# A change to a kernel

A Trainium2 kernel in raw Bass. Each change is traced through the code before it is run; then its result is given, and at the end why.

## The inputs

From the reference program:

~~~python
D_MODEL = 1024
BATCH = 1
SEQ = 128
DEPTH = 2
DEC_BATCH = 1
DEC_SEQ = 512
PAST_LEN = 128
GRID_W = 64
GLA_HEADS = 4
GLA_DK = 128
GLA_DV = 256
GLA_LOWRANK = 16
GLA_TAU = 16.0
GLA_CHUNK = 64
FNET_GROUPS = 4
FNET_DG = 128
PEER_HEADS = 8
PEER_NKEYS = 128
PEER_DQ = 256
PEER_TOPK = 16
PEER_EXPERTS = PEER_NKEYS * PEER_NKEYS
PEER_BLOCK = 128
ROPE_THETA = 10000.0
EPS = 1e-6
QK_W = GLA_HEADS * GLA_DK
V_W = GLA_HEADS * GLA_DV
F_W = FNET_GROUPS * FNET_DG
IN_W = 2 * QK_W + 2 * V_W + 2 * GLA_LOWRANK + F_W + 2 * D_MODEL
kernel_name = "hybrid_gla_fnet_peer_diffusion_step"
_drawn_inputs = setup_inputs
def setup_inputs(seed: int = 0) -> dict:
    key = jax.random.key(seed)
    ks = jax.random.split(key, 24)
    f32 = jnp.float32
    nrm = lambda k, shape, s: jax.random.normal(k, shape, f32) * s
    D = D_MODEL
    return {
        "x_prompt": nrm(ks[0], (BATCH, SEQ, D), 1.0),
        "x_sample": nrm(ks[1], (DEC_BATCH, DEC_SEQ, D), 1.0),
        "state_gla": nrm(ks[2], (DEC_BATCH, DEPTH, 2, GLA_HEADS, GLA_DK, GLA_DV), 2.0),
        "c": nrm(ks[3], (DEC_BATCH, D), 1.0),
        "c_ctx": nrm(ks[4], (D,), 1.0),
        "w_mod": nrm(ks[5], (DEPTH, D, 6 * D), 0.5 * D ** -0.5),
        "b_mod": nrm(ks[6], (DEPTH, 6 * D), 0.02),
        "norm1": 1.0 + nrm(ks[7], (DEPTH, D), 0.02),
        "w_in": nrm(ks[8], (DEPTH, D, IN_W), D ** -0.5),
        "w_af": nrm(ks[9], (DEPTH, GLA_LOWRANK, QK_W), GLA_LOWRANK ** -0.5),
        "b_af": nrm(ks[10], (DEPTH, QK_W), 0.1),
        "w_ab": nrm(ks[11], (DEPTH, GLA_LOWRANK, QK_W), GLA_LOWRANK ** -0.5),
        "b_ab": nrm(ks[12], (DEPTH, QK_W), 0.1),
        "gla_norm": 1.0 + nrm(ks[13], (DEPTH, V_W), 0.02),
        "w_gla_out": nrm(ks[14], (DEPTH, V_W, D), V_W ** -0.5),
        "w_four_out": nrm(ks[15], (DEPTH, F_W, D), F_W ** -0.5),
        "w_out": nrm(ks[16], (DEPTH, D, D), D ** -0.5),
        "norm2": 1.0 + nrm(ks[17], (DEPTH, D), 0.02),
        "w_query": nrm(ks[18], (DEPTH, D, PEER_HEADS * PEER_DQ), D ** -0.5),
        "sub_keys": nrm(ks[19], (DEPTH, PEER_HEADS, 2, PEER_NKEYS, PEER_DQ // 2), (PEER_DQ // 2) ** -0.5),
        "expert_u": nrm(ks[20], (DEPTH, PEER_EXPERTS, D), D ** -0.5),
        "expert_v": nrm(ks[21], (DEPTH, PEER_EXPERTS, D), 1.0),
        "final_norm": 1.0 + nrm(ks[22], (D,), 0.02),
    }
def setup_inputs(seed=0):
    import zlib
    import numpy as np
    out = dict(_drawn_inputs(seed))
    spreads = {}
    factors = {'state_gla': 2.973, 'gla_norm': 3.782, 'final_norm': 2.822}
    for name, (base, spread) in spreads.items():
        noise = np.random.default_rng([zlib.crc32(name.encode()), seed]).standard_normal(out[name].shape)
        drawn = base * np.exp(spread * noise) if base else spread * noise
        out[name] = __import__('jax').numpy.asarray(drawn.astype(out[name].dtype))
    for name, factor in factors.items():
        out[name] = (out[name] * factor).astype(out[name].dtype)
    return out
~~~

## The kernel

This version passes the check below. Parts that the changes do not touch are left out, as marked.

~~~python
from contextlib import ExitStack
import concourse.bass as bass
import numpy as np
from concourse import mybir
F32 = mybir.dt.float32
F32R = mybir.dt.float32r
U32 = mybir.dt.uint32
ALU = mybir.AluOpType
ACT = mybir.ActivationFunctionType
AX_X = mybir.AxisListType.X
P = 128
D = 1024
KC = D // P
DEPTH = 2
TP, TS = 128, 512
T = TP + TS
NT = T // P
GRID_W = 64
HEADS, DV = 4, 256
# ... lines 20 to 25 left out
PH = 8
NKEYS = 128
TOPK = 16
WIDE, NARROW = 4, 4
NWIDE = WIDE * TOPK
NCAND = NWIDE + (TOPK - WIDE) * NARROW
# ... lines 32 to 39 stand in the diff
Q0, K0, V0 = 0, QK_W, 2 * QK_W
R0 = V0 + V_W
# ... lines 42 to 44 left out
ZF0 = ZG0 + D
C_ID, C_IOTA, C_ROT, C_COS, C_SIN = 0, 128, 256, 384, 896
C_MF, C_MB, C_RESET, C_CDSD = 1408, 1536, 1664, 2304
C_W = 2560
START = 32
SLOTS = 6
WCOLS = 256
MOD_B = 6 * D // (SLOTS * WCOLS)
OUT_SLOTS = [4, 5, 0, 1]
# ... lines 54 to 61 stand in the diff
    rot = np.zeros((128, 128))
    for base in (0, 64):
# ... lines 64 to 91 left out
def build(nc, x_prompt, x_sample, state_gla, c, c_ctx, w_mod, b_mod, norm1, w_in, w_af, b_af, w_ab, b_ab,
# ... lines 93 to 97 left out
    def place(name, shape, dt=F32, at=None):
        n = int(np.prod(shape[1:])) * 4
        off = cursor[0] if at is None else at[0]
        t = nc.alloc_sbuf_tensor_at(name, shape, dt, offset=off)
        nxt = (off + n + 31) & ~31
        if at is None:
            cursor[0] = nxt
        else:
            at[0] = nxt
        return t
    cst_at = cursor[0]
    cst = place("cst", [P, C_W])
    xT = place("xT", [P, KC, T])
    hL = place("hL", [P, KC, T], F32R, at=[cursor[0]])
    hT = place("hT", [P, KC, T])
# ... lines 113 to 115 left out
    lbase = place("lbase", [P, 1])
# ... lines 117 to 121 left out
    modT = place("modT", [P, 48, 2])
# ... lines 123 to 150 left out
    ring0 = nc.sbuf_usable_end - SLOTS * KC * WCOLS * 4 & ~31
# ... lines 152 to 157 left out
    slot = [place(f"slot{i}", [P, KC, WCOLS], at=rg) for i in range(SLOTS - 1)] + [last_slot]
# ... lines 159 to 175 left out
        n, at = (KC if i < 3 else GROUPS), ring0 + (i + 1) * KC * WCOLS * 4
# ... lines 177 to 182 left out
    for i, number in enumerate(OUT_SLOTS):
        at = ring0 + (number + 1) % SLOTS * KC * WCOLS * 4
        oraw.append(place(f"oraw{i}", [P, KC, P], at=[at]))
        owL.append(place(f"owL{i}", [P, KC, P], F32R, at=[at]))
        owH.append(place(f"owH{i}", [P, KC, P], F32R, at=[at + KC * P * 4]))
    sg.append(place("sg0", [P, T], at=[ring0 + 4 * KC * WCOLS * 4 + 2 * GROUPS * P * 4]))
# ... lines 189 to 223 stand in the diff
    ident = cst[:, C_ID:C_ID + 128]
    rotT = cst[:, C_ROT:C_ROT + 128]
    iota = cst[:, C_IOTA:C_IOTA + 128]
    cos, sin = cst[:, C_COS:C_COS + TS], cst[:, C_SIN:C_SIN + TS]
    mask = [cst[:, C_MF:C_MF + 128].bitcast(U32), cst[:, C_MB:C_MB + 128].bitcast(U32)]
    reset = cst[:, C_RESET:C_RESET + T]
    cdsd = cst[:, C_CDSD:C_CDSD + 256]
    with ExitStack() as ctx:
        pair = [ctx.enter_context(nc.psum_tensor(f"pair{i}", [P, D], F32)) for i in range(4)]
        ps = [pair[i // 2][:, (i % 2) * 512:(i % 2 + 1) * 512] for i in range(8)]
        semaphores = []
        def sem(name):
            semaphores.append(ctx.enter_context(nc.semaphore(name)))
            return semaphores[-1]
        def pool_load(name):
            return ctx.enter_context(nc.semaphore(name))
# ... lines 240 to 246 stand in the diff
        s_set = sem("constants_set")
# ... lines 248 to 261 left out
        s_zm, s_ym, s_ze, s_mg, s_out, s_x1 = (sem("z_mm"), sem("y_mm"), sem("z_exp"), sem("merged"), sem("out_mm"),
# ... lines 263 to 267 left out
        s_ms, s_owh, s_owl = sem("merged_split"), sem("w_out_high"), sem("w_out_low")
# ... lines 269 to 276 stand in the diff
                                            sem("diagonals_ready"))
        s_pv, s_on2, s_ot, s_xu, s_x2 = (sem("v_rows_added"), sem("expert_out_copied"), sem("expert_out_turned"),
# ... lines 279 to 281 left out
        s_mr, s_mt, s_scf = sem("mod_row_copied"), sem("mod_turned"), sem("scores_used")
        s_passed = sem("waits_passed")
        def hold(eng, semaphore, value):
            eng.wait_ge(semaphore, value)
            eng.sem_inc(s_passed, 1)
        for n, semaphore in enumerate(semaphores):
# ... lines 288 to 290 left out
        ZC, OC = KC, KC
        def wcols_at(w, l, c0):
            return w[l][:, bass.ds(c0, WCOLS)].rearrange("(c p) n -> p c n", p=P)
# ... lines 294 to 296 left out
        def _(sp):
# ... lines 298 to 300 left out
            sp.dma_start(xnat[:, 1:NT, :], x_sample[0].rearrange("(t p) d -> p t d", p=P)).then_inc(s_x, 16)
# ... lines 302 to 308 stand in the diff
                        sp.dma_start(slot[s][:, :, :], wcols_at(w_mod, l, b * (SLOTS * WCOLS) + s * WCOLS)).then_inc(s_slot[s], 16)
                hold(sp, s_mod, l * (MOD_B * SLOTS) + MOD_B * SLOTS + START)
                with sp.Fori(0, HEADS) as h:
                    it = l * HEADS + h
                    hold(sp, s_qk, it + START)
                    sp.dma_start(slot[0][:, :, 0:P], w_in[l][:, bass.ds(h * P + Q0, P)].rearrange("(c p) n -> p c n", p=P)).then_inc(s_slot[0], 16)
                    sp.dma_start(slot[0][:, :, P:2 * P], w_in[l][:, bass.ds(h * P + K0, P)].rearrange("(c p) n -> p c n", p=P)).then_inc(s_slot[0], 16)
                    hold(sp, s_vm, it + START)
                    sp.dma_start(slot[1][:, :, :], wcols_at(w_in, l, h * DV + V0)).then_inc(s_slot[1], 16)
                    hold(sp, s_rm, it + START)
                    sp.dma_start(slot[2][:, :, :], wcols_at(w_in, l, h * DV + R0)).then_inc(s_slot[2], 16)
                    hold(sp, s_um, it + START)
                    sp.dma_start(slot[3][:, :, 0:P], w_in[l][:, bass.ds(h * P + U0, P)].rearrange("(c p) n -> p c n", p=P)).then_inc(s_slot[3], 16)
# ... lines 322 to 326 left out
                with sp.Fori(0, ZC) as z:
                    n = l * ZC + z
                    for i in range(4):
                        hold(sp, s_part[i], n + START)
                        w, c0 = ((w_in, ZG0), (w_in, ZF0), (w_gla_out, 0), (w_four_out, 0))[i]
                        sp.dma_start(wraw[i][:, :, :], w[l][:, bass.ds(z * P + c0, P)].rearrange("(c p) n -> p c n", p=P)).then_inc(s_slot[i], 16)
                hold(sp, s_f1, (l + 1) * (2 * NT) + START)
                for chunk in range(OC):
                    i = chunk % 4
                    if chunk >= 4:
                        hold(sp, s_out, l * OC + (chunk - 3) + START)
# ... lines 338 to 347 stand in the diff
            hold(sp, s_y, 32 + START)
        @block.gpsimd
        def _(pool):
# ... lines 351 to 353 left out
            with pool.Fori(0, DEPTH) as l:
# ... lines 355 to 364 left out
                with pool.Fori(0, HEADS) as h:
                    it = l * HEADS + h
                    hold(pool, s_gate, it + START)
                    pool.dma_start(wab[0:LOWRANK, 0, :], w_af[l][:, bass.ds(h * P, P)]).then_inc(s_wab, 16)
                    pool.dma_start(wab[LOWRANK:2 * LOWRANK, 1, :], w_ab[l][:, bass.ds(h * P, P)]).then_inc(s_wab, 16)
                    hold(pool, s_om, it * 3 + START)
# ... lines 371 to 418 stand in the diff
                return pe.matmul(out, lhsT, rhs, start=first, stop=last)
            def both(big, small, lhsT, rhs, first, last):
                mm(big, lhsT, rhs[:, TP:T], first, last)
                return mm(small, lhsT, rhs[:, 0:TP], first, last)
            HALF = T // 2
            halves = [slice(0, HALF), slice(HALF, T)]
# ... lines 425 to 439 left out
            pe.transpose(ps[7][:, 0:24], rows0[:, :], ident[0:24, 0:24]).then_inc(s_rowsT, 1)
# ... lines 441 to 452 left out
            with pe.Fori(0, DEPTH) as l:
# ... lines 454 to 497 left out
                def head(h, more):
# ... lines 499 to 530 left out
                    for d in range(2):
                        for t in range(NT):
                            dst = ps[5][:, d * P:(d + 1) * P] if t == 0 else ps[4 + 2 * d][:, (t - 1) * P:t * P]
                            tt = slice(t * P, (t + 1) * P)
# ... lines 535 to 547 left out
                    for t in range(NT):
                        bank, at = 4 + t // 2, (t % 2) * DV
# ... lines 550 to 599 left out
                with pe.Fori(0, ZC) as z:
                    n = l * ZC + z
                    for i in range(4):
# ... lines 603 to 605 left out
                        elif i == 2:
                            pe.wait_ge(s_mg, n + START)
# ... lines 608 to 615 left out
                for chunk in range(OC):
                    i = chunk % 4
                    pe.wait_ge(s_owl, l * OC + chunk + 1 + START)
                    if chunk >= 4:
                        pe.wait_ge(s_x1, l * OC + (chunk - 3) + START)
                    for k in range(KC):
                        if chunk == 0 and k == 0:
                            pe.wait_ge(s_ze, l * ZC + ZC + START)
# ... lines 624 to 626 left out
                        last = three(2 * i, owH[i][:, k, :], owL[i][:, k, :], mH[:, k, :], mL[:, k, :], k == 0, k == KC - 1)
# ... lines 628 to 692 stand in the diff
            for t in range(NT):
# ... lines 694 to 702 left out
        def _(act):
            def af(out, in_, fn, **kw):
                return nc.scalar.activation(out, in_, fn, **kw)
# ... lines 706 to 711 left out
            def squares(before, chunk_ready=None, after_chunk=None):
                for k in range(KC):
                    if chunk_ready is not None:
                        act.wait_ge(chunk_ready[0], chunk_ready[1] + k + 1 + START)
                    af(hT[:, k, :], xT[:, k, :], ACT.Square).then_inc(s_sq, 1)
# ... lines 717 to 725 left out
            with act.Fori(0, DEPTH) as l:
# ... lines 727 to 804 left out
                def gates(z, more):
# ... lines 806 to 809 left out
                    act.wait_ge(s_mg, n + START)
# ... lines 811 to 828 left out
                gates(ZC - 1, False)
                def high_out(chunk):
                    if chunk < OC:
                        i = chunk % 4
                        act.wait_ge(s_slot[OUT_SLOTS[i]], 16 * (fills_before(OUT_SLOTS[i], l) + OUT_FILLS[i] + chunk // 4 + 1) + START)
                        af(owH[i][:, :, :], oraw[i][:, :, :], ACT.Copy).then_inc(s_owh, 1)
# ... lines 835 to 871 stand in the diff
                        act.wait_ge(s_pv, l * (NT * PICKS) + (n - 1) * GS + START)
# ... lines 873 to 881 stand in the diff
        def _(dve):
            v = nc.vector
            tt, ts, stt = v.tensor_tensor, v.tensor_scalar, v.scalar_tensor_tensor
            def normalise(which):
                for k in which:
                    tt(hT[:, k, :], xT[:, k, :], rs[:, :], ALU.mult)
# ... lines 888 to 907 left out
            for i in range(2 * NT):
                dve.wait_ge(s_xt, i + 1 + START)
                t, j = i // 2, i % 2
                v.tensor_copy(xT[:, 4 * j:4 * j + 4, t * P:(t + 1) * P], ps[j][:, :].rearrange("p (a n) -> p a n", a=4)).then_inc(s_xc, 1)
# ... lines 912 to 920 left out
            with dve.Fori(0, DEPTH) as l:
# ... lines 922 to 1035 left out
                def merge(z, more):
# ... lines 1037 to 1056 left out
                    tt(mT[:, bass.ds(z, 1), :].rearrange("p a n -> p (a n)"), sg[0][:, :], sg[1][:, :], ALU.add).then_inc(s_mg, 1)
# ... lines 1058 to 1069 left out
                tt(mL[:, KC - 1, :], mT[:, KC - 1, :], mH[:, KC - 1, :].bitcast(F32), ALU.subtract).then_inc(s_ms, 1)
                for chunk in range(2, 4):
                    low_out(chunk)
                for chunk in range(OC):
                    dve.wait_ge(s_out, l * OC + chunk + 1 + START)
                    bank = 2 * (chunk % 4)
                    for a, lo, hi in ((0, 0, TP), (1, TP, T // 2), (1, T // 2, T)):
                        part = ps[bank][:, lo:hi] if hi <= T // 2 else ps[bank + 1][:, 0:T // 2]
                        last = stt(xT[:, chunk, lo:hi], part, modT[:, 16 + chunk, a:a + 1], xT[:, chunk, lo:hi], ALU.mult, ALU.add)
                    last.then_inc(s_x1, 1)
# ... lines 1080 to 1130 stand in the diff
                    dve.drain()
                    for s in range(2):
# ... lines 1133 to 1197 stand in the diff
            for i in range(2 * NT):
                dve.wait_ge(s_yt, i + 1 + START)
                t, j = i // 2, i % 2
                v.tensor_copy(ynat[:, t, j * 512:(j + 1) * 512], ps[4 + j][:, :]).then_inc(s_yc, 1)
def fills_before(s, l):
    return l * FILLS[s]
# ... lines 1204 to 1233 left out
~~~

## The check

Each version is built for the chip and then run in the instruction-level simulator with its race detector on. The run must end, and the outputs must be finite and agree with the reference within bounds. A version can fail by a data race, a semaphore race, a deadlock, NaN or inf, wrong values, a read of memory that it has not written, or a refusal by the build. The simulator fills memory that was never written with NaN and refuses most reads of bytes that still belong to an earlier tile.

## Change 1, to the kernel above

~~~diff
--- before.py
+++ after.py
@@ -32,8 +32,12 @@
 EXPERTS = NKEYS * NKEYS
 PICKS = PH * TOPK
 GS = 8
+HALF_G = PICKS // (2 * GS)
 NG = PICKS // GS
-U_RING, V_RING = 16, 16
+U_RING, V_RING = 8, 8
+HH = PH // 2
+UNITS = 2 * NT
+Q_GROUPS = {0: 0, 1: 1, 3: 2, 4: 3, 6: 4, 8: 5, 10: 6, 11: 7}
 EPS = 1e-6
 ROPE_THETA = 10000.0
 LOWEST = -3.0e38
@@ -54,8 +58,9 @@
 HEAD_FILLS = MOD_B
 MERGE_FILLS = [HEAD_FILLS + 2 * HEADS] + 3 * [HEAD_FILLS + HEADS]
 OUT_FILLS = [MOD_B, MOD_B, MERGE_FILLS[0] + KC, MERGE_FILLS[1] + KC]
-QUERY_FILLS = OUT_FILLS[2] + 2
-FILLS = [QUERY_FILLS + PH, OUT_FILLS[3] + 2, MERGE_FILLS[2] + KC, MERGE_FILLS[3] + KC, MOD_B + 2, MOD_B + 2]
+QUERY_SLOTS = [2, 3]
+QUERY_FILLS = [MERGE_FILLS[i] + KC for i in QUERY_SLOTS]
+FILLS = [OUT_FILLS[2] + 2, OUT_FILLS[3] + 2, QUERY_FILLS[0] + PH, QUERY_FILLS[1] + PH, MOD_B + 2, MOD_B + 2]
 def constants():
     c = np.zeros((P, C_W), np.float32)
     c[:, C_ID:C_ID + 128] = np.eye(128)
@@ -189,35 +194,38 @@
     sg.append(place("sg1", [P, T], at=[uT_at]))
     assert uT_at + T * 4 <= ring0
     p = [base]
-    wsel = place("wsel", [P, 3, NT, P], at=p)
+    wts = place("wts", [P, NT, P], at=p)
     idx = place("idx", [P, NT, P], U32, at=p)
-    pq = [p[0]]
-    qryT = place("qryT", [P, 2, T], at=pq)
-    skey = place("skey", [P, 2, P], at=pq)
-    skT = place("skT", [P, 2, P], at=pq)
-    sc = place("sc", [P, NT, 2, P], at=pq)
-    top = place("top", [P, NT, 2, TOPK], at=pq)
-    ti = place("ti", [P, NT, 2, TOPK], U32, at=pq)
-    tif = place("tif", [P, 2, NT, TOPK], at=pq)
-    cand = place("cand", [P, NT, NCAND], at=pq)
-    best = place("best", [P, NT, TOPK], at=pq)
-    sel = place("sel", [P, NT, TOPK], U32, at=pq)
-    parts_int = place("parts_int", [P, 4, NT, TOPK], U32, at=pq)
-    parts = place("parts", [P, 4, NT, TOPK], at=pq)
-    place_no = place("place_no", [P, NT, TOPK], at=pq)
-    step = place("step", [P, 2, NT, TOPK], at=pq)
-    rank_ab = place("rank_ab", [P, 2, NT, TOPK], at=pq)
-    hot = place("hot", [P, 2, NT, TOPK, TOPK], at=pq)
-    bsum = place("bsum", [P, NT], at=pq)
-    assert pq[0] <= ring0
+    sc = place("sc", [P, HH, 2, P], at=p)
+    hot = place("hot", [P, HH, TOPK, TOPK], at=p)
+    top = place("top", [P, HH, 2, TOPK], at=p)
+    ti = place("ti", [P, HH, 2, TOPK], U32, at=p)
+    tif = place("tif", [P, 2, HH, TOPK], at=p)
+    cand = place("cand", [P, HH, NCAND], at=p)
+    best = place("best", [P, HH, TOPK], at=p)
+    sel = place("sel", [P, HH, TOPK], U32, at=p)
+    parts_int = place("parts_int", [P, 4, HH, TOPK], U32, at=p)
+    parts = place("parts", [P, 4, HH, TOPK], at=p)
+    place_no = place("place_no", [P, HH, TOPK], at=p)
+    step = place("step", [P, 2, HH, TOPK], at=p)
+    rank_ab = place("rank_ab", [P, 2, HH, TOPK], at=p)
+    keyf = place("keyf", [P, 2, HH, TOPK], at=p)
+    bsum = place("bsum", [P, HH], at=p)
+    skey = [place(f"skey{i}", [P, 2, P], at=p) for i in range(2)]
+    skT = place("skT", [P, 2 * PH, P], at=p)
+    qp = [p[0]]
+    qryP = place("qryP", [P, 2 * PH, TP], at=qp)
+    qryL = place("qryL", [P, 2 * PH, TS], at=p)
     e = [p[0]]
     ubuf = [place(f"ubuf{i}", [P, D], at=e) for i in range(U_RING)]
     vbuf = [place(f"vbuf{i}", [P, D], at=e) for i in range(V_RING)]
-    diag = [place(f"diag{i}", [P, GS, P], at=e) for i in range(2)]
     araw = [place(f"araw{i}", [P, GS], at=e) for i in range(2)]
     gel = [place(f"gel{i}", [P, GS], at=e) for i in range(2)]
     coef = [place(f"coef{i}", [P, GS], at=e) for i in range(2)]
-    onat = place("onat", [P, D], at=e)
+    assert e[0] <= ring0 + 3 * KC * WCOLS * 4, (e[0], ring0)
+    onat = place("onat", [P, D], at=[ring0 + 3 * KC * WCOLS * 4])
+    e = [ring0 + 5 * KC * WCOLS * 4]
+    diag = [place(f"diag{i}", [P, GS, P], at=e) for i in range(2)]
     assert e[0] <= nc.sbuf_usable_end, (e[0], nc.sbuf_usable_end)
     xnat = place("xnat", [P, NT, D], at=[base])
     ynat = place("ynat", [P, NT, D], at=[base])
@@ -240,7 +248,7 @@
         s_const, s_x, s_rows = sem("const_loaded"), sem("x_loaded"), pool_load("rows_loaded")
         s_slot = [sem(f"slot{i}_loaded") for i in range(SLOTS)]
         s_wlr, s_wab, s_init, s_table = pool_load("wlr_loaded"), pool_load("wab_loaded"), pool_load("states_loaded"), sem("table_loaded")
-        s_skey = pool_load("subkeys_loaded")
+        s_skey = [pool_load(f"subkeys{i}_loaded") for i in range(2)]
         s_gu = [pool_load(f"u_rows{i}_gathered") for i in range(U_RING)]
         s_gv = [pool_load(f"v_rows{i}_gathered") for i in range(V_RING)]
         s_new, s_y = sem("new_state_stored"), sem("y_stored")
@@ -269,8 +277,7 @@
         s_hms, s_os, s_fs = sem("mixer_h_split"), sem("o_split"), sem("fourier_split")
         s_qm, s_qc, s_kt, s_ktc, s_sm, s_sc = (sem("query_mm"), sem("query_copied"), sem("keys_turned"),
                                               sem("keys_copied"), sem("score_mm"), sem("scores_copied"))
-        s_eq, s_key = sem("rank_onehots"), sem("keys_resolved")
-        s_d, s_e, s_sel = sem("best_minus_max"), sem("best_exp"), sem("slots_chosen")
+        s_d, s_e = sem("best_minus_max"), sem("best_exp")
         s_tab = sem("tables_loaded")
         s_idx = sem("experts_chosen")
         s_xn, s_dot, s_gel, s_coef, s_diag = (sem("x_natural"), sem("dots_done"), sem("gelu_done"), sem("coef_ready"),
@@ -302,7 +309,7 @@
             with sp.Fori(0, DEPTH) as l:
                 hold(sp, s_x2, l * KC + START)
                 hold(sp, s_out, l * OC + START)
-                hold(sp, s_qm, l * PH + START)
+                hold(sp, s_qm, l * (2 * PH) + START)
                 with sp.Fori(0, MOD_B) as b:
                     for s in range(SLOTS):
                         hold(sp, s_mod, l * (MOD_B * SLOTS) + b * SLOTS + START)
@@ -338,10 +345,12 @@
                     elif i >= 2:
                         hold(sp, s_part[i - 2], l * ZC + ZC + START)
                     sp.dma_start(oraw[i][:, :, :], w_out[l][:, chunk * P:(chunk + 1) * P].rearrange("(c p) n -> p c n", p=P)).then_inc(s_slot[OUT_SLOTS[i]], 16)
-                hold(sp, s_out, l * OC + (OC - 1) + START)
-                with sp.Fori(0, PH) as h:
-                    hold(sp, s_qm, l * PH + h + START)
-                    sp.dma_start(slot[0][:, :, :], wcols_at(w_query, l, h * WCOLS)).then_inc(s_slot[0], 16)
+                hold(sp, s_mg, l * ZC + ZC + START)
+                for i in range(2 * PH):
+                    if i >= 2:
+                        hold(sp, s_qm, l * (2 * PH) + i - 1 + START)
+                    s = QUERY_SLOTS[i % 2]
+                    sp.dma_start(slot[s][:, :, :], wcols_at(w_query, l, (i % PH) * WCOLS)).then_inc(s_slot[s], 16)
             hold(sp, s_yc, NT * 2 + START)
             sp.dma_start(y_prompt[0], ynat[:, 0, :]).then_inc(s_y, 16)
             sp.dma_start(y_sample[0].rearrange("(t p) d -> p t d", p=P), ynat[:, 1:NT, :]).then_inc(s_y, 16)
@@ -371,48 +380,28 @@
                     for d in range(2):
                         pool.dma_start(hist[:, d, 3, :], state_gla[0, l, d, h]).then_inc(s_init, 16)
                 hold(pool, s_x1, l * OC + OC + START)
-                def load_keys(h):
-                    hold(pool, s_kt, l * PH + h + START)
-                    pool.dma_start(skey[:, :, :], sub_keys[l, h].rearrange("s k d -> k s d")).then_inc(s_skey, 16)
-                def resolve(h, sides):
-                    hold(pool, s_eq, l * PH + h + 1 + START)
-                    flat = hot[:, 0:sides, :, :, :].rearrange("p s t k a -> p (s t) k a")
-                    keys = tif[:, 0:sides, :, :].rearrange("p s t a -> p (s t) a")
-                    nc.gpsimd.tensor_tensor(flat, flat, keys.unsqueeze(2).to_broadcast([P, sides * NT, TOPK, TOPK]), ALU.mult)
-                    n = TOPK // 2
-                    while n > 1:
-                        pool.drain()
-                        nc.gpsimd.tensor_tensor(flat[:, :, :, 0:n], flat[:, :, :, 0:n], flat[:, :, :, n:2 * n], ALU.add)
-                        n //= 2
-                    pool.drain()
-                    nc.gpsimd.tensor_tensor(wsel[:, 1:1 + sides, :, bass.ds(h * TOPK, TOPK)], hot[:, 0:sides, :, :, 0],
-                                            hot[:, 0:sides, :, :, 1],
-                                            ALU.add).then_inc(s_key, 1)
-                load_keys(0)
-                with pool.Fori(0, PH - 1) as h:
-                    load_keys(h + 1)
-                    resolve(h, 2)
-                resolve(PH - 1, 1)
-                hold(pool, s_idx, l + 1 + START)
-                def gather_u(n, j):
-                    at = n * GS + j
-                    if j == 0 and n >= U_RING // GS:
-                        hold(pool, s_dot, l * (NT * NG) + n - U_RING // GS + 1 + START)
+                for h in range(PH):
+                    if h >= 2:
+                        hold(pool, s_kt, l * PH + h - 1 + START)
+                    pool.dma_start(skey[h % 2][:, :, :], sub_keys[l, h].rearrange("s k d -> k s d")).then_inc(s_skey[h % 2], 16)
+                def gather_u(at):
+                    if at % (PICKS // 2) == 0:
+                        hold(pool, s_idx, l * UNITS + at // (PICKS // 2) + 1 + START)
+                    if at >= U_RING and at % 2 == 0:
+                        hold(pool, s_dot, l * (NT * PICKS) + at - U_RING + 2 + START)
                     pool.indirect_dma_start(ubuf[at % U_RING][:, :], None, u_rows, bass.IndirectOffsetOnAxis(
                         ap=idx[:, at // PICKS, at % PICKS:at % PICKS + 1], axis=0)).then_inc(s_gu[at % U_RING], 16)
-                def gather_v(n, j):
-                    at = n * GS + j
-                    if at >= V_RING:
-                        hold(pool, s_pv, l * (NT * PICKS) + at - V_RING + 1 + START)
+                def gather_v(at):
+                    if at >= V_RING and at % 2 == 0:
+                        hold(pool, s_pv, l * (NT * PICKS) + at - V_RING + 2 + START)
                     pool.indirect_dma_start(vbuf[at % V_RING][:, :], None, v_rows, bass.IndirectOffsetOnAxis(
                         ap=idx[:, at // PICKS, at % PICKS:at % PICKS + 1], axis=0)).then_inc(s_gv[at % V_RING], 16)
-                for j in range(GS):
-                    gather_u(0, j)
-                for n in range(NT * NG):
-                    for j in range(GS):
-                        if n + 1 < NT * NG:
-                            gather_u(n + 1, j)
-                        gather_v(n, j)
+                for at in range(GS):
+                    gather_u(at)
+                for at in range(NT * PICKS):
+                    if at + GS < NT * PICKS:
+                        gather_u(at + GS)
+                    gather_v(at)
         @block.tensor
         def _(pe):
             def mm(out, lhsT, rhs, first, last):
@@ -628,65 +617,96 @@
                     last.then_inc(s_out, 1)
                 pe.wait_ge(s_x1, l * OC + OC + START)
                 sum_squares(2 * l + 1)
-                def queries(h, it, first=False):
-                    pe.wait_ge(s_slot[0], 16 * (fills_before(0, l) + QUERY_FILLS) + 16 * h + 16 + START)
-                    pe.wait_ge(s_qc, it + START)
+                def query_weights(i):
+                    s = QUERY_SLOTS[i % 2]
+                    pe.wait_ge(s_slot[s], 16 * (fills_before(s, l) + QUERY_FILLS[i % 2] + i // 2 + 1) + START)
+                    return slot[s]
+                def context_queries(h):
+                    w = query_weights(h)
+                    if h >= 2:
+                        pe.wait_ge(s_ktc, l * PH + h - 1 + START)
+                    bank = ps[6 + h % 2]
+                    pe.wait_ge(s_skey[h % 2], 16 * (l * (PH // 2) + h // 2 + 1))
+                    for j in range(2):
+                        last = pe.transpose(bank[:, (2 + j) * P:(3 + j) * P], skey[h % 2][:, j, :], ident)
+                    last.then_inc(s_kt, 1)
                     for j in range(2):
                         for k in range(KC):
-                            if first and j == 0:
+                            if h == 0 and j == 0:
                                 pe.wait_ge(s_h, l * (2 * KC) + KC + k + 1 + START)
-                            last = both(ps[2 * j][:, :], ps[2 * j + 1][:, 0:TP], slot[0][:, k, j * P:(j + 1) * P],
-                                        hT[:, k, :], k == 0, k == KC - 1)
+                            last = mm(bank[:, j * P:(j + 1) * P], w[:, k, j * P:(j + 1) * P], hT[:, k, 0:TP], k == 0, k == KC - 1)
                     last.then_inc(s_qm, 1)
-                    pe.wait_ge(s_skey, 16 * it + 16)
-                    pe.wait_ge(s_ktc, it + START)
+                def latent_queries(h):
+                    w = query_weights(PH + h)
+                    pe.wait_ge(s_qc, l * (2 * PH) + PH + h + START)
+                    if h == 0:
+                        pe.wait_ge(s_ktc, l * PH + PH + START)
                     for j in range(2):
-                        last = pe.transpose(ps[7][:, j * P:(j + 1) * P], skey[:, j, :], ident)
-                    last.then_inc(s_kt, 1)
-                def scores(it):
-                    pe.wait_ge(s_ktc, it + 1 + START)
-                    pe.wait_ge(s_qc, it + 1 + START)
-                    pe.wait_ge(s_sc, it + START)
-                    for t in range(NT):
-                        for j in range(2):
-                            at = (t % 2) * 256 + j * P
-                            last = mm(ps[4 + t // 2][:, at:at + P], qryT[:, j, t * P:(t + 1) * P], skT[:, j, :], True, True)
+                        for k in range(KC):
+                            last = mm(ps[6 + j][:, :], w[:, k, j * P:(j + 1) * P], hT[:, k, TP:T], k == 0, k == KC - 1)
+                    last.then_inc(s_qm, 1)
+                def score(h, t):
+                    for j in range(2):
+                        q = qryP[:, 2 * h + j, :] if t == 0 else qryL[:, 2 * h + j, (t - 1) * P:t * P]
+                        at = (h % HH) * 2 * P + j * P
+                        last = mm(pair[2][:, at:at + P], q, skT[:, 2 * h + j, :], True, True)
+                    return last
+                def context_scores(h):
+                    pe.wait_ge(s_qc, l * (2 * PH) + h + 1 + START)
+                    pe.wait_ge(s_ktc, l * PH + h + 1 + START)
+                    if h == HH:
+                        pe.wait_ge(s_sc, l * UNITS + 1 + START)
+                    last = score(h, 0)
+                    if h % HH == HH - 1:
+                        last.then_inc(s_sm, 1)
+                def latent_scores(u):
+                    pe.wait_ge(s_sc, l * UNITS + u + START)
+                    pe.wait_ge(s_qc, l * (2 * PH) + PH + (u % 2 + 1) * HH + START)
+                    for h in range((u % 2) * HH, (u % 2 + 1) * HH):
+                        last = score(h, u // 2)
                     last.then_inc(s_sm, 1)
-                queries(0, l * PH, first=True)
-                with pe.Fori(0, PH - 1) as h:
-                    scores(l * PH + h)
-                    queries(h + 1, l * PH + h + 1)
-                scores(l * PH + PH - 1)
-                pe.wait_ge(s_sc, l * PH + PH + START)
                 def turn_x(t):
-                    if t >= 2:
-                        pe.wait_ge(s_dot, l * (NT * NG) + (t - 1) * NG + START)
+                    if t >= 1:
+                        pe.wait_ge(s_dot, l * (NT * PICKS) + t * PICKS + START)
                     for k in range(KC):
-                        last = pe.transpose(pair[t % 2][:, k * P:(k + 1) * P], hT[:, k, t * P:(t + 1) * P], ident)
+                        last = pe.transpose(pair[0][:, k * P:(k + 1) * P], hT[:, k, t * P:(t + 1) * P], ident)
                     last.then_inc(s_xn, 1)
                 def turn_out(t):
                     pe.wait_ge(s_on2, l * NT + t + 1 + START)
+                    if t == 0:
+                        pe.wait_ge(s_qc, l * (2 * PH) + 2 * PH + START)
+                    else:
+                        pe.wait_ge(s_xu, l * (NT - 1) + t + START)
                     for k in range(KC):
-                        last = pe.transpose(pair[2 + t % 2][:, k * P:(k + 1) * P], onat[:, k * P:(k + 1) * P], ident)
+                        last = pe.transpose(pair[3][:, k * P:(k + 1) * P], onat[:, k * P:(k + 1) * P], ident)
                     last.then_inc(s_ot, 1)
-                turn_x(0)
-                turn_x(1)
+                for h in range(PH):
+                    context_queries(h)
+                    if h == 0:
+                        turn_x(0)
+                    else:
+                        context_scores(h - 1)
+                context_scores(PH - 1)
                 for n in range(NT * NG):
                     t, g = n // NG, n % NG
-                    if g == 0 and t >= 2:
-                        pe.wait_ge(s_xu, l * (NT - 1) + t - 1 + START)
+                    if g == 0 and t >= 1:
+                        pe.wait_ge(s_on2, l * NT + t + START)
                     pe.wait_ge(s_diag, l * (NT * NG) + n + 1 + START)
                     for j in range(GS):
                         at = n * GS + j
                         pe.wait_ge(s_gv[at % V_RING], gathered(V_RING, l, at))
                         for q in range(2):
-                            last = mm(pair[2 + t % 2][:, q * 512:(q + 1) * 512], diag[n % 2][:, j, :],
+                            last = mm(pair[1][:, q * 512:(q + 1) * 512], diag[n % 2][:, j, :],
                                       vbuf[at % V_RING][:, q * 512:(q + 1) * 512], at % PICKS == 0, at % PICKS == PICKS - 1)
                         last.then_inc(s_pv, 1)
-                    if g == 3 and t >= 1:
+                    if n in Q_GROUPS:
+                        latent_queries(Q_GROUPS[n])
+                    if n % HALF_G == 5 and n // HALF_G + 2 < UNITS:
+                        latent_scores(n // HALF_G + 2)
+                    if g == NG - 2 and t < NT - 1:
+                        turn_x(t + 1)
+                    if g == 1 and t >= 1:
                         turn_out(t - 1)
-                    if g == 9 and 1 <= t < NT - 1:
-                        turn_x(t + 1)
                 turn_out(NT - 1)
                 sum_squares(2 * l + 2)
             pe.wait_ge(s_h, (2 * DEPTH + 1) * KC + START)
@@ -835,37 +855,36 @@
                 for chunk in range(4):
                     high_out(chunk)
                 squares(2 * l + 1, (s_x1, l * OC), lambda k: high_out(k + 4))
-                def query_copies(it):
-                    act.wait_ge(s_qm, it + 1 + START)
-                    act.wait_ge(s_sm, it + START)
-                    for j in range(2):
-                        af(qryT[:, j, TP:T], ps[2 * j][:, :], ACT.Copy)
-                        last = af(qryT[:, j, 0:TP], ps[2 * j + 1][:, 0:TP], ACT.Copy)
-                    last.then_inc(s_qc, 1)
-                    act.wait_ge(s_kt, it + 1 + START)
-                    af(skT[:, :, :], ps[7][:, 0:2 * P], ACT.Copy).then_inc(s_ktc, 1)
-                def select_head(it, more):
-                    act.wait_ge(s_sm, it + 1 + START)
-                    act.wait_ge(s_scf, it + START)
-                    af(sc[:, 0:2, :, :], ps[4][:, :], ACT.Copy)
-                    af(sc[:, 2:4, :, :], ps[5][:, :], ACT.Copy)
-                    af(sc[:, 4, :, :], ps[6][:, 0:2 * P], ACT.Copy).then_inc(s_sc, 1)
-                    if more:
-                        query_copies(it + 1)
-                    act.wait_ge(s_d, it + 1 + START)
+                halves3 = pair[3][:, :].rearrange("p (b n) -> p b n", b=2)
+                def context_query_copies(h):
+                    bank = ps[6 + h % 2]
+                    act.wait_ge(s_qm, l * (2 * PH) + h + 1 + START)
+                    af(qryP[:, 2 * h:2 * h + 2, :], bank[:, 0:2 * P].rearrange("p (j n) -> p j n", j=2), ACT.Copy).then_inc(s_qc, 1)
+                    af(skT[:, 2 * h:2 * h + 2, :], bank[:, 2 * P:4 * P].rearrange("p (j n) -> p j n", j=2), ACT.Copy).then_inc(s_ktc, 1)
+                def latent_query_copies(h):
+                    act.wait_ge(s_qm, l * (2 * PH) + PH + h + 1 + START)
+                    af(qryL[:, 2 * h:2 * h + 2, :], halves3, ACT.Copy).then_inc(s_qc, 1)
+                def score_copies(u):
+                    act.wait_ge(s_sm, l * UNITS + u + 1 + START)
+                    act.wait_ge(s_scf, l * UNITS + u + START)
+                    af(sc[:, :, :, :].rearrange("p h s k -> p (h s k)"), pair[2][:, :], ACT.Copy).then_inc(s_sc, 1)
+                def exps(u):
+                    act.wait_ge(s_d, l * UNITS + u + 1 + START)
                     af(best[:, :, :], best[:, :, :], ACT.Exp).then_inc(s_e, 1)
-                query_copies(l * PH)
-                with act.Fori(0, PH - 1) as h:
-                    select_head(l * PH + h, True)
-                select_head(l * PH + PH - 1, False)
                 def copy_out(t):
                     act.wait_ge(s_pv, l * (NT * PICKS) + (t + 1) * PICKS + START)
                     if t >= 1:
                         act.wait_ge(s_ot, l * NT + t + START)
-                    af(onat[:, :], pair[2 + t % 2][:, :], ACT.Copy).then_inc(s_on2, 1)
+                    af(onat[:, :], pair[1][:, :], ACT.Copy).then_inc(s_on2, 1)
+                for h in range(PH):
+                    context_query_copies(h)
+                    if h == HH:
+                        score_copies(0)
+                score_copies(1)
+                exps(0)
                 for n in range(NT * NG):
                     t, g = n // NG, n % NG
-                    act.wait_ge(s_dot, l * (NT * NG) + n + 1 + START)
+                    act.wait_ge(s_dot, l * (NT * PICKS) + (n + 1) * GS + START)
                     af(gel[n % 2][:, :], araw[n % 2][:, :], ACT.Gelu_apprx_tanh).then_inc(s_gel, 1)
                     act.wait_ge(s_coef, l * (NT * NG) + n + 1 + START)
                     if n >= 2:
@@ -873,9 +892,14 @@
                     for j in range(GS):
                         last = af(diag[n % 2][:, j, :], ident, ACT.Copy, scale=coef[n % 2][:, j:j + 1])
                     last.then_inc(s_diag, 1)
-                    if g == 2 and t >= 1:
-                        copy_out(t - 1)
-                copy_out(NT - 1)
+                    if n - 1 in Q_GROUPS:
+                        latent_query_copies(Q_GROUPS[n - 1])
+                    if n % HALF_G == 6 and n // HALF_G + 2 < UNITS:
+                        score_copies(n // HALF_G + 2)
+                    if n % HALF_G == 3 and n // HALF_G + 1 < UNITS:
+                        exps(n // HALF_G + 1)
+                    if g == NG - 1:
+                        copy_out(t)
                 squares(2 * l + 2, (s_x2, l * KC))
             act.wait_ge(s_new, DEPTH * HEADS * 2 * 16 + START)
         @block.vector
@@ -1080,51 +1104,60 @@
                     if 1 <= chunk <= 4:
                         low_out(chunk + 3)
                 norm(2 * l + 1, lambda k, q: nscale[:, 1, k, q:q + 1], lambda k, q: modT[:, 24 + k, q:q + 1])
-                def choose(h, more):
-                    it = l * PH + h
-                    hold(dve, s_sc, it + 1 + START)
-                    lists = [(t, s) for t in range(NT) for s in range(2)]
+                def choose(u):
+                    t, first = u // 2, (u % 2) * HH * TOPK
+                    own = slice(first, first + HH * TOPK)
+                    hold(dve, s_sc, l * UNITS + u + 1 + START)
+                    lists = [(h, s) for h in range(HH) for s in range(2)]
                     for rank in range(2):
                         r8 = slice(8 * rank, 8 * rank + 8)
-                        for t, s in lists:
-                            v.max(top[:, t, s, r8], sc[:, t, s, :])
                         dve.drain()
-                        for t, s in lists:
-                            last = v.max_index(ti[:, t, s, r8], top[:, t, s, r8], sc[:, t, s, :])
-                        if rank == 1:
-                            last.then_inc(s_scf, 1)
+                        for i, (h, s) in enumerate(lists):
+                            v.max(top[:, h, s, r8], sc[:, h, s, :])
+                            if i % 4 == 3:
+                                yield
+                        dve.drain()
+                        for i, (h, s) in enumerate(lists):
+                            last = v.max_index(ti[:, h, s, r8], top[:, h, s, r8], sc[:, h, s, :])
+                            if rank == 1 and i == 2 * HH - 1:
+                                last.then_inc(s_scf, 1)
+                            if i % 4 == 3:
+                                yield
                         dve.drain()
                         if rank == 0:
-                            for t, s in lists:
-                                v.match_replace(sc[:, t, s, :], top[:, t, s, r8], sc[:, t, s, :], LOWEST)
-                            dve.drain()
+                            for i, (h, s) in enumerate(lists):
+                                v.match_replace(sc[:, h, s, :], top[:, h, s, r8], sc[:, h, s, :], LOWEST)
+                                if i % 4 == 3:
+                                    yield
                     for c0, a0, na, nb in ((0, 0, WIDE, TOPK), (NWIDE, WIDE, TOPK - WIDE, NARROW)):
                         tt(cand[:, :, c0:c0 + na * nb].rearrange("p t (a b) -> p t a b", b=nb),
-                           top[:, :, 0, a0:a0 + na].unsqueeze(3).to_broadcast([P, NT, na, nb]),
-                           top[:, :, 1, 0:nb].unsqueeze(2).to_broadcast([P, NT, na, nb]), ALU.add)
-                    dve.drain()
+                           top[:, :, 0, a0:a0 + na].unsqueeze(3).to_broadcast([P, HH, na, nb]),
+                           top[:, :, 1, 0:nb].unsqueeze(2).to_broadcast([P, HH, na, nb]), ALU.add)
+                    yield
                     for rank in range(2):
                         r8 = slice(8 * rank, 8 * rank + 8)
-                        for t in range(NT):
-                            v.max(best[:, t, r8], cand[:, t, :])
                         dve.drain()
-                        for t in range(NT):
-                            v.max_index(sel[:, t, r8], best[:, t, r8], cand[:, t, :])
+                        for h in range(HH):
+                            v.max(best[:, h, r8], cand[:, h, :])
+                        dve.drain()
+                        for h in range(HH):
+                            v.max_index(sel[:, h, r8], best[:, h, r8], cand[:, h, :])
+                        yield
                         dve.drain()
                         if rank == 0:
-                            for t in range(NT):
-                                v.match_replace(cand[:, t, :], best[:, t, r8], cand[:, t, :], LOWEST)
-                            dve.drain()
+                            for h in range(HH):
+                                v.match_replace(cand[:, h, :], best[:, h, r8], cand[:, h, :], LOWEST)
+                            yield
                     v.tensor_copy(bsum[:, :], best[:, :, 0])
                     for i, (bits, op) in enumerate(((4, ALU.logical_shift_right), (TOPK - 1, ALU.bitwise_and),
                                                     (2, ALU.logical_shift_right), (NARROW - 1, ALU.bitwise_and))):
                         ts(parts_int[:, i, :, :], sel[:, :, :], bits, None, op)
                     v.tensor_copy(place_no[:, :, :], sel[:, :, :])
-                    dve.drain()
-                    tt(best[:, :, :], best[:, :, :], bsum[:, :].unsqueeze(2).to_broadcast([P, NT, TOPK]), ALU.subtract).then_inc(s_d, 1)
+                    v.tensor_copy(tif[:, :, :, :], ti[:, :, :, :].rearrange("p h s k -> p s h k"))
+                    dve.drain()
+                    tt(best[:, :, :], best[:, :, :], bsum[:, :].unsqueeze(2).to_broadcast([P, HH, TOPK]), ALU.subtract).then_inc(s_d, 1)
                     v.tensor_copy(parts[:, :, :, :], parts_int[:, :, :, :])
-                    dve.wait_ge(s_key, it + START)
-                    v.tensor_copy(tif[:, :, :, :], ti[:, :, :, :].rearrange("p t s k -> p s t k"))
+                    yield
                     dve.drain()
                     stt(step[:, 0, :, :], parts[:, 2, :, :], float(NWIDE // NARROW - WIDE), parts[:, 0, :, :], ALU.subtract, ALU.subtract)
                     tt(step[:, 1, :, :], parts[:, 3, :, :], parts[:, 1, :, :], ALU.subtract)
@@ -1133,65 +1166,68 @@
                         stt(step[:, s, :, :], place_no[:, :, :], float(NWIDE), step[:, s, :, :], ALU.is_ge, ALU.mult)
                     dve.drain()
                     tt(rank_ab[:, :, :, :], parts[:, 0:2, :, :], step[:, :, :, :], ALU.add)
-                    dve.drain()
                     for s in range(2):
-                        last = tt(hot[:, s, :, :, :].rearrange("p t k a -> p (t k) a"),
-                                  rank_ab[:, s, :, :].rearrange("p t k -> p (t k)").unsqueeze(2).to_broadcast([P, NT * TOPK, TOPK]),
-                                  iota[:, 0:TOPK].unsqueeze(1).to_broadcast([P, NT * TOPK, TOPK]), ALU.is_equal)
-                        if s == 1 if more else s == 0:
-                            last.then_inc(s_eq, 1)
-                    if not more:
+                        yield
                         dve.drain()
-                        tt(hot[:, 1, :, :, :], hot[:, 1, :, :, :],
-                           tif[:, 1, :, :].unsqueeze(2).to_broadcast([P, NT, TOPK, TOPK]), ALU.mult)
+                        tt(hot[:, :, :, :].rearrange("p h k a -> p (h k) a"),
+                           rank_ab[:, s, :, :].rearrange("p h k -> p (h k)").unsqueeze(2).to_broadcast([P, HH * TOPK, TOPK]),
+                           iota[:, 0:TOPK].unsqueeze(1).to_broadcast([P, HH * TOPK, TOPK]), ALU.is_equal)
                         dve.drain()
-                        v.tensor_reduce(wsel[:, 2, :, bass.ds(h * TOPK, TOPK)], hot[:, 1, :, :, :], AX_X, ALU.add)
-                    dve.wait_ge(s_e, it + 1 + START)
+                        tt(hot[:, :, :, :], hot[:, :, :, :], tif[:, s, :, :].unsqueeze(2).to_broadcast([P, HH, TOPK, TOPK]), ALU.mult)
+                        yield
+                        dve.drain()
+                        v.tensor_reduce(keyf[:, s, :, :], hot[:, :, :, :], AX_X, ALU.add)
+                    dve.drain()
+                    stt(keyf[:, 0, :, :], keyf[:, 0, :, :], float(NKEYS), keyf[:, 1, :, :], ALU.mult, ALU.add)
+                    dve.drain()
+                    ts(idx[:, t, own], keyf[:, 0, :, :].rearrange("p h k -> p (h k)"), lbase[:, :], None, ALU.add).then_inc(s_idx, 1)
+                    yield
+                    dve.wait_ge(s_e, l * UNITS + u + 1 + START)
                     v.tensor_reduce(bsum[:, :], best[:, :, :], AX_X, ALU.add)
                     dve.drain()
                     v.reciprocal(bsum[:, :], bsum[:, :])
                     dve.drain()
-                    tt(wsel[:, 0, :, bass.ds(h * TOPK, TOPK)], best[:, :, :],
-                       bsum[:, :].unsqueeze(2).to_broadcast([P, NT, TOPK]), ALU.mult).then_inc(s_sel, 1)
-                with dve.Fori(0, PH - 1) as h:
-                    choose(h, True)
-                choose(PH - 1, False)
-                dve.drain()
-                dve.wait_ge(s_key, l * PH + PH + START)
-                stt(wsel[:, 1, :, :], wsel[:, 1, :, :], float(NKEYS), wsel[:, 2, :, :], ALU.mult, ALU.add)
-                dve.drain()
-                ts(idx[:, :, :], wsel[:, 1, :, :], lbase[:, :], None, ALU.add).then_inc(s_idx, 1)
-                dve.drain()
-                ts(lbase[:, :], lbase[:, :], float(EXPERTS), None, ALU.add)
+                    tt(wts[:, t, own].rearrange("p (h k) -> p h k", k=TOPK), best[:, :, :],
+                       bsum[:, :].unsqueeze(2).to_broadcast([P, HH, TOPK]), ALU.mult)
+                    dve.drain()
                 def coefficients(n):
                     t, g = n // NG, n % NG
                     dve.wait_ge(s_gel, l * (NT * NG) + n + 1 + START)
-                    tt(coef[n % 2][:, :], gel[n % 2][:, :], wsel[:, 0, t, g * GS:(g + 1) * GS], ALU.mult).then_inc(s_coef, 1)
+                    tt(coef[n % 2][:, :], gel[n % 2][:, :], wts[:, t, g * GS:(g + 1) * GS], ALU.mult).then_inc(s_coef, 1)
                 def update(t):
                     dve.wait_ge(s_ot, l * NT + t + 1 + START)
                     at = slice(t * P, (t + 1) * P)
                     q = 0 if t == 0 else 1
                     for k in range(KC):
-                        last = stt(xT[:, k, at], pair[2 + t % 2][:, k * P:(k + 1) * P], modT[:, 40 + k, q:q + 1], xT[:, k, at],
+                        last = stt(xT[:, k, at], pair[3][:, k * P:(k + 1) * P], modT[:, 40 + k, q:q + 1], xT[:, k, at],
                                    ALU.mult, ALU.add)
                         if t == NT - 1:
                             last.then_inc(s_x2, 1)
                     if t < NT - 1:
                         last.then_inc(s_xu, 1)
+                for _ in choose(0):
+                    pass
                 for n in range(NT * NG):
                     t, g = n // NG, n % NG
+                    if n % HALF_G == 0:
+                        picking = choose(n // HALF_G + 1) if n // HALF_G + 1 < UNITS else iter(())
                     if g == 0:
                         dve.wait_ge(s_xn, l * NT + t + 1 + START)
                     for j in range(GS):
                         at = n * GS + j
                         dve.wait_ge(s_gu[at % U_RING], gathered(U_RING, l, at))
-                        last = v.tensor_tensor_reduce(ubuf[at % U_RING][:, :], pair[t % 2][:, :], ubuf[at % U_RING][:, :],
-                                                      1.0, 0.0, ALU.mult, ALU.add, araw[n % 2][:, j:j + 1])
+                        v.tensor_tensor_reduce(ubuf[at % U_RING][:, :], pair[0][:, :], ubuf[at % U_RING][:, :],
+                                               1.0, 0.0, ALU.mult, ALU.add, araw[n % 2][:, j:j + 1]).then_inc(s_dot, 1)
                         if j == 1 and n >= 1:
                             coefficients(n - 1)
-                    last.then_inc(s_dot, 1)
-                    if g == 8 and t >= 1:
+                        if j % 2 == 1:
+                            next(picking, None)
+                    if n % HALF_G == HALF_G - 1:
+                        for _ in picking:
+                            pass
+                    if g == 4 and t >= 1:
                         update(t - 1)
+                ts(lbase[:, :], lbase[:, :], float(EXPERTS), None, ALU.add)
                 coefficients(NT * NG - 1)
                 update(NT - 1)
             norm(2 * DEPTH, lambda k, q: cols0[:, 16 + k:17 + k], lambda k, q: None)
~~~

### Trace

1. The diff in order.
   - Constants: rings 16 to 8; HALF_G = 8, HH = 4, UNITS = 10; a Q_GROUPS table; query weights move from slot 0 to slots 2 and 3, with new FILLS.
   - SBUF: wts, idx, half-head selection tiles, two skey, skT, qryP and qryL at one address, rings, onat at `ring0 + 3*8192`, diag at `ring0 + 5*8192`.
   - Semaphores: s_skey becomes a list; s_eq, s_key and s_sel go.
   - SP: 16 query loads. Pool: key loads, pairwise-held gathers, no `resolve`.
   - PE: context queries, latent queries inside the expert loop, scores in pair[2], x in pair[0], v sums in pair[1], turned output in pair[3].
   - ACT: matching copies. DVE: `choose` as a generator among the dots; s_dot counts single dots.

2. Fill counts. Slot 2 gets eight query loads (i even), slot 3 eight. `query_weights(i)` waits for `QUERY_FILLS[i % 2] + i // 2 + 1`: i=0 gives +1, i=9 gives +5, i=15 gives +8, and FILLS adds PH to both. Slots 0 and 1 end at OUT_FILLS + 2. SP reloads at i=2 after s_qm 1 and at i=15 after s_qm 14, the previous user of that slot. The counts agree.

3. Are slots 2 and 3 free when SP starts? From `(number + 1) % SLOTS`, slot s lies at location (s+1)%6, so they are locations 3 and 4. Output weights use locations 5, 0, 1, 2. Location 4 also holds sg0, whose last reader is the merge add with `.then_inc(s_mg, 1)`. `hold(sp, s_mg, l * ZC + ZC + START)` covers it, and the merge needs the products of the weights there.

4. Do qryP and qryL collide? qryP takes 8192 bytes from p[0], and qryL 32768 from the same address. ACT first writes qryL in `latent_query_copies(0)`, after s_qm 9. PE raises that in n=0, behind `context_scores(PH - 1)`, the last qryP reader. MATMULs complete in program order (the Trainium skill, TensorE page), so the reads are over.

5. onat shares location 3 with slot 2. The last slot 2 reader is head 6's latent query in n=10; `copy_out(0)` waits for s_pv 128, raised in n=15. Diag is on location 5, whose output weights ended before s_x1. The ring buffers reach below location 3, and their gathers wait for s_x1 and s_idx. SP's next mod loads wait for s_x2, after the last diag, onat and ring reads.

6. Space. New bytes before the rings: 2560+2560+4096+4096+1536+1792+512+2048+256+1024+512+32+2048+8192+32768 = 64032. Adding 65536 and 192 gives 129760, which must end by ring0+24576, so about 154336 from base to the end. The old layout needed 10240+131072+8192+192+4096 = 153792. The need grows by about 544 bytes. Base and its small tiles are left out, so the margin cannot be formed. Diag ends at ring0+49152, within the ring.

7. Context phase. Head h uses ps[6 + h%2]: queries in columns 0:256, turned keys in 256:512. Head 2 waits for s_ktc 1, issued behind head 0's query copy on ACT's FIFO queue. The matmul start clears bits, not data, so the turned keys survive. skey[h%2] is refilled after s_kt h-1, and each of its semaphores gets 4 loads per layer, matching `l * (PH // 2) + h // 2 + 1`. Scores 0-3 raise s_sm 1. Head 4's scores wait for s_sc 1, which ACT raises after `context_query_copies(4)`; PE already issued that head's query. `score_copies(1)` needs s_scf 1, which DVE raises before it needs s_e. No cycle.

8. Head 0's key transposes now precede any s_h wait. Could `sum_squares` own bank 6 or 7? Its destination is left out. If so, the norm's PSUM reader would be unordered with the transpose. The same omitted bank matters at the layer end, where `update(4)` reads pair[3] while squares follow chunk by chunk. This remains unproved. `turn_x(0)` on pair[0] follows all eight s_h waits.

9. Gathers. Pool issues u0..u7, then u8 after s_dot 2 and v0. At at=8, u16 waits for s_dot 10 and v8 for s_pv 2. DVE reaches dots 8 and 9, then `coefficients(0)`, so ACT builds diag 0 and PE can use v0..v7. Middle: v40 waits for s_pv 34, in group 4, whose diag needs dots through 41; u41 is issued before v41 and behind v40. Correction: u41 is issued at at=33, behind v32 (s_pv 26, in group 3), so group 4 can proceed. End: u639 is covered by the even hold, s_dot 632. Each hold releases two complete buffers.

10. Latent queries. Heads 0-3 run in n=0,1,3,4, copied by ACT in n=1,2,4,5. Head 3 waits for s_qc 11, ACT's copy in n=4, which depends on DVE's n=5 second dot, available. `latent_scores(2)` in n=5 wants s_qc 12, copied at ACT n=5; that needs dot 49, u49 at at=41 behind v40, s_pv 34, already raised. Heads 4-7 are copied by n=12, before unit 3's scores in n=13. Last: unit 9 scores in n=61.

11. The generator. Ten yields finish both ranks of lists, the fifteenth follows s_d, the twentieth follows s_idx, and the twenty-first call waits for s_e. Four calls per group put s_d in n=3 and the s_e wait in n=5. ACT issues `exps(1)` in n=3 after coef 3, produced by DVE in n=4. The wait is met. Unit 1's idx exists by n=4, before u64 at at=56. Unit 9 is picked in n=64..71, before lbase changes.

12. Same-engine dependences across yields. Each max, max_index, match_replace and next max is separated by a drain. The segments for parts, hot, keyf, idx and the weight division have drains too, and the generator ends with one after wts. sc is overwritten only after s_scf, and best after the s_e wait. The VectorE page's stale read is answered by these drains.

13. Tile turnover. `turn_x(1)` in n=14 waits for 128 dots; v118 needs s_pv 112, already raised, so u127 can be issued. PE n=16 waits for s_on2 1, ACT's copy at n=15. `turn_out(0)` in n=17 waits for s_qc 16 on pair[3]; later ones wait for s_xu t, raised by `update(t-1)` at g=4 of tile t. The last copy is at n=79 and the last turn follows. Pair[2] scores wait for s_sc u, so no bank is read and written together.

14. Operands. `tensor_tensor_reduce` has one PSUM input, Pool touches no PSUM, copies to SBUF are fp32, and views have at most three free dimensions after dropping unit indices, apart from contiguous or four-dimensional patterns of tif and parts kept from before. idx is U32 from exact small integers.

15. No printed line gives a failure. The riskiest new access is the qryL write over qryP, closed by s_qm behind the last context score on PE. Left open are the omitted sum_squares bank, which would make a race, and 544 bytes of space, which would make a refusal. The forecast is a pass.

Verdict before the run: it passes the check (chance of passing: 75 in 100).

### Result

The version passed the check. It also gave the right result on a Trainium2 chip.

## Why change 1 passed

A near version failed with a data race:

~~~text
PsumBankConflict: PSUM bank conflict (core 0): Activation READ(pair3) and the earlier PE WRITE(pair3) both use PSUM bank 6, partitions 0-31, and nothing orders them: the earlier instruction is PE instruction #2965 and engine Activation is only synchronized with PE instructions through #2950.
Prior Instruction I-8348 :  PE Matmult out=[dt.float32@pair3_set+256:[[1024, 128], [1, 128]]] in=[dt.float32@hT_52_set+2560:[[5120, 128], [1, 128]], dt.float32@slot3_96_set+1024:[[2048, 128], [1, 128]]] start_tensor_calc=False stop_tensor_calc=False tile_size=(128, 128) tile_position=(0, 0) 
[cut]
~~~

From that version to this one:

~~~diff
--- before.py
+++ after.py
@@ -625,17 +625,16 @@
                     w = query_weights(h)
                     if h >= 2:
-                        pe.wait_ge(s_qc, l * (2 * PH) + h - 1 + START)
                         pe.wait_ge(s_ktc, l * PH + h - 1 + START)
-                    at = (h % 2) * 2 * P
+                    bank = ps[6 + h % 2]
+                    pe.wait_ge(s_skey[h % 2], 16 * (l * (PH // 2) + h // 2 + 1))
+                    for j in range(2):
+                        last = pe.transpose(bank[:, (2 + j) * P:(3 + j) * P], skey[h % 2][:, j, :], ident)
+                    last.then_inc(s_kt, 1)
                     for j in range(2):
                         for k in range(KC):
                             if h == 0 and j == 0:
                                 pe.wait_ge(s_h, l * (2 * KC) + KC + k + 1 + START)
-                            last = mm(ps[6 + j][:, at:at + P], w[:, k, j * P:(j + 1) * P], hT[:, k, 0:TP], k == 0, k == KC - 1)
+                            last = mm(bank[:, j * P:(j + 1) * P], w[:, k, j * P:(j + 1) * P], hT[:, k, 0:TP], k == 0, k == KC - 1)
                     last.then_inc(s_qm, 1)
-                    pe.wait_ge(s_skey[h % 2], 16 * (l * (PH // 2) + h // 2 + 1))
-                    for j in range(2):
-                        last = pe.transpose(ps[6 + j][:, at + P:at + 2 * P], skey[h % 2][:, j, :], ident)
-                    last.then_inc(s_kt, 1)
                 def latent_queries(h):
                     w = query_weights(PH + h)
@@ -859,9 +858,8 @@
                 halves3 = pair[3][:, :].rearrange("p (b n) -> p b n", b=2)
                 def context_query_copies(h):
-                    at = (h % 2) * 2 * P
+                    bank = ps[6 + h % 2]
                     act.wait_ge(s_qm, l * (2 * PH) + h + 1 + START)
-                    af(qryP[:, 2 * h:2 * h + 2, :], halves3[:, :, at:at + P], ACT.Copy).then_inc(s_qc, 1)
-                    act.wait_ge(s_kt, l * PH + h + 1 + START)
-                    af(skT[:, 2 * h:2 * h + 2, :], halves3[:, :, at + P:at + 2 * P], ACT.Copy).then_inc(s_ktc, 1)
+                    af(qryP[:, 2 * h:2 * h + 2, :], bank[:, 0:2 * P].rearrange("p (j n) -> p j n", j=2), ACT.Copy).then_inc(s_qc, 1)
+                    af(skT[:, 2 * h:2 * h + 2, :], bank[:, 2 * P:4 * P].rearrange("p (j n) -> p j n", j=2), ACT.Copy).then_inc(s_ktc, 1)
                 def latent_query_copies(h):
                     act.wait_ge(s_qm, l * (2 * PH) + PH + h + 1 + START)
@@ -899,5 +897,5 @@
                     if n % HALF_G == 6 and n // HALF_G + 2 < UNITS:
                         score_copies(n // HALF_G + 2)
-                    if n % HALF_G == 5 and n // HALF_G + 1 < UNITS:
+                    if n % HALF_G == 3 and n // HALF_G + 1 < UNITS:
                         exps(n // HALF_G + 1)
                     if g == NG - 1:
~~~

The riskiest spot is the handover of pair[3] between heads. `bank = ps[6 + h % 2]` keeps all of one head, queries and turned keys, in one bank, so ACT copies head 0 from bank 6 while PE writes head 1 into bank 7. Bank 6 is written again only by head 2, behind `pe.wait_ge(s_ktc, l * PH + h - 1 + START)`. ACT is FIFO and issues the key copy after the query copy, so s_ktc 1 covers both. The transposes now precede the query matmuls, so s_qm covers them too.

The near version put every head in both banks, `ps[6 + j][:, at:at + P]`, and alternated only columns. Its message names a PE write at `pair3_set+256` with `slot3` weights: an odd head's query in bank 6, unordered with an ACT read of pair3, likely head 0's copy. The rule is the PSUM page's: engines must be kept apart per bank × quadrant, whatever the columns; message and page agree.

The same step moved `exps` from residue 5 to 3. At 5, DVE's s_e wait in n=5 would precede the coefficients(5) that ACT needs first: likely a deadlock, not run.

The trace in hindsight. The forecast was right. Step 7 decided it: one bank per head, and head 2 held by s_ktc 1 behind head 0's query copy. Step 11 closes the other risk, the s_e wait, by placing exps(1) in n=3. Step 9 first put u41 behind v40, which is false, and corrected itself on the spot; Step 6 lacked the base address and step 8 lacked the `sum_squares` bank, both left out. The accepted build settles the 544 bytes. The simulator pass settles step 8's race only for the simulator; the correct chip run showed no harm there.

To carry over. When a change double-buffers PSUM between TensorE and ScalarE, check that the two buffers lie in different banks, not just different columns, and that the wait before reuse covers every copy out of that bank.
